# A change to a kernel

A Trainium2 kernel in Tile for eight cores. Each change is traced through the code before it is run; then its result is given, and at the end why.

## The inputs

From the reference program:

~~~python
D_MODEL = 2048
BATCH = 1
SEQ = 512
DEPTH = 1
CHUNK = 64
D_MIX = D_MODEL
D_LRU = D_MIX // 2
D_POOL = D_MIX - D_LRU
LRU_HEADS = 16
LRU_HEAD_DIM = D_LRU // LRU_HEADS
CONV_WIDTH = 4
LRU_C = 8.0
POOL_WINDOWS = (2, 4, 8, 16)
POOL_GROUPS = len(POOL_WINDOWS)
POOL_GROUP_DIM = D_POOL // POOL_GROUPS
D_FF = ((8 * D_MODEL + 3 * 256 - 1) // (3 * 256)) * 256
N_MOD = 6
EPS = 1e-6
kernel_name = "hybrid_rglru_pool_swiglu_adaln"
_drawn_inputs = setup_float32
def setup_float32(seed: int = 0) -> dict:
    key = jax.random.key(0)
    ks = jax.random.split(key, 24)
    f32 = jnp.float32
    nrm = lambda k, shape, s: jax.random.normal(k, shape, f32) * s
    a0 = jax.random.uniform(ks[12], (DEPTH, D_LRU), f32, 0.9, 0.999)
    s0 = a0 ** (1.0 / LRU_C)
    lam = jnp.log(s0) - jnp.log1p(-s0)
    return {
        "x": nrm(ks[0], (BATCH, SEQ, D_MODEL), 1.0),
        "c": nrm(ks[1], (BATCH, D_MODEL), 1.0),
        "w_ada": nrm(ks[2], (DEPTH, D_MODEL, N_MOD * D_MODEL), 0.5 * D_MODEL ** -0.5),
        "b_ada": nrm(ks[3], (DEPTH, N_MOD * D_MODEL), 0.02),
        "g_norm_mix": 1.0 + nrm(ks[4], (DEPTH, D_MODEL), 0.05),
        "w_in": nrm(ks[5], (DEPTH, D_MODEL, 2 * D_LRU + D_POOL), D_MODEL ** -0.5),
        "w_conv": nrm(ks[6], (DEPTH, CONV_WIDTH, D_LRU), CONV_WIDTH ** -0.5),
        "b_conv": nrm(ks[7], (DEPTH, D_LRU), 0.02),
        "w_rg_a": nrm(ks[8], (DEPTH, LRU_HEADS, LRU_HEAD_DIM, LRU_HEAD_DIM), LRU_HEAD_DIM ** -0.5),
        "b_rg_a": nrm(ks[9], (DEPTH, D_LRU), 0.02),
        "w_rg_i": nrm(ks[10], (DEPTH, LRU_HEADS, LRU_HEAD_DIM, LRU_HEAD_DIM), LRU_HEAD_DIM ** -0.5),
        "b_rg_i": nrm(ks[11], (DEPTH, D_LRU), 0.02),
        "lru_lambda": lam,
        "w_pool": nrm(ks[13], (DEPTH, POOL_GROUPS, POOL_GROUP_DIM, POOL_GROUP_DIM), POOL_GROUP_DIM ** -0.5),
        "ls_pool": 1.0 + nrm(ks[14], (DEPTH, POOL_GROUPS, POOL_GROUP_DIM), 0.1),
        "w_out": nrm(ks[15], (DEPTH, D_MIX, D_MODEL), D_MIX ** -0.5),
        "g_norm_ffn": 1.0 + nrm(ks[16], (DEPTH, D_MODEL), 0.05),
        "w_ffn_gate": nrm(ks[17], (DEPTH, D_MODEL, D_FF), D_MODEL ** -0.5),
        "w_ffn_up": nrm(ks[18], (DEPTH, D_MODEL, D_FF), D_MODEL ** -0.5),
        "w_ffn_down": nrm(ks[19], (DEPTH, D_FF, D_MODEL), D_FF ** -0.5),
        "g_norm_final": 1.0 + nrm(ks[20], (D_MODEL,), 0.05),
    }
def setup_float32(seed=0):
    import zlib
    import numpy as np
    out = dict(_drawn_inputs(seed))
    spreads = {}
    factors = {'g_norm_mix': 3.609,
     'b_conv': 4.122,
     'b_rg_a': 25.373,
     'b_rg_i': 8.0,
     'ls_pool': 2.951,
     'g_norm_ffn': 3.991}
    for name, (base, spread) in spreads.items():
        noise = np.random.default_rng([zlib.crc32(name.encode()), seed]).standard_normal(out[name].shape)
        drawn = base * np.exp(spread * noise) if base else spread * noise
        out[name] = __import__('jax').numpy.asarray(drawn.astype(out[name].dtype))
    for name, factor in factors.items():
        out[name] = (out[name] * factor).astype(out[name].dtype)
    return out
def setup_inputs():
    return {k: jnp.asarray(v).astype(jnp.bfloat16) for k, v in setup_float32(0).items()}
~~~

## The kernel

This version passes the check below.

~~~python
import ml_dtypes
import numpy as np
import concourse.bass as bass
from concourse import mybir
from concourse.replica_groups import get_hbm_peer
CORES = ("core_a", "core_b", "hbm")
F = mybir.ActivationFunctionType
A = mybir.AluOpType
BF = mybir.dt.bfloat16
F32 = mybir.dt.float32
EPS = 1e-6
def input_shard_spec():
    last = (None, CORES)
    return {
        "g_norm_mix": last,
        "g_norm_ffn": last,
        "w_conv": (None, None, CORES),
        "b_conv": last,
        "b_rg_a": last,
        "b_rg_i": last,
        "lru_lambda": last,
        "w_rg_a": (None, CORES, None, None),
        "w_rg_i": (None, CORES, None, None),
        "w_pool": (None, ("core_a", "core_b"), None, "hbm"),
        "ls_pool": (None, ("core_a", "core_b"), "hbm"),
        "w_out": (None, None, CORES),
        "w_ffn_gate": (None, None, CORES),
        "w_ffn_up": (None, None, CORES),
        "w_ffn_down": (None, None, CORES),
        "g_norm_final": (CORES,),
    }
def pool_bands():
    out = np.zeros((8, 128, 272), np.float32)
    s = np.arange(128)[:, None]
    t = np.arange(128)[None, :]
    for r in range(8):
        w = 2 ** (r // 2 + 1)
        inside = (s <= t) & (s > t - w)
        out[r, :, 0:128] = inside / np.minimum(t + 1, w) - (s == t)
        out[r, :, 128:256] = inside / w - (s == t)
        t2 = np.arange(16)[None, :] + 128
        out[r, :, 256:272] = (s > t2 - w) / w
    return out.astype(ml_dtypes.bfloat16)
def kernel(tc, ins, outs):
    nc = tc.nc
    out = outs[0][0]
    T = 256
    CUT = 128
    K = 1024
    band_dram = nc.inline_tensor(pool_bands(), name="pool_bands")
    ident_dram = nc.inline_tensor(np.eye(128).astype(ml_dtypes.bfloat16), name="ident128")
    dve, act, pe, pool, sp = nc.vector, nc.scalar, nc.tensor, nc.gpsimd, nc.sync
    E = mybir.EngineType
    X = mybir.AxisListType.X
    with tc.sbuf_pool(name="keep", bufs=1) as keep, \
         tc.sbuf_pool(name="r1", bufs=1) as r1, \
         tc.sbuf_pool(name="r2", bufs=1) as r2p, \
         tc.sbuf_pool(name="r4", bufs=1) as r4, \
         tc.psum_pool(name="ps", bufs=8) as psp, \
         tc.manual_schedule(engines={E.PE, E.Activation, E.DVE, E.Pool, E.SP}):
        def ps_tile(dtype=F32):
            return psp.tile([128, 512 if dtype == F32 else 1024], dtype, tag="ps", name="ps")
        def kt(shape, dtype, name, bufs=None):
            return keep.tile(shape, dtype, name=name, tag=name, bufs=bufs)
        place = {"hst": 40 * K + 2112}
        at = 40 * K + 2112 + 2048
        for n, b in (("xc", 1024), ("gl", 1024), ("tr", 1024), ("ti", 1024), ("a", 1024), ("tn", 1024), ("xcb", 512), ("sq2", 256), ("x1b2", 512)):
            place[n] = at
            at += 2 * b
        place["x1"] = place["xc"]
        def et(shape, dtype, name, bufs=None):
            if name in place:
                return r2p.tile(shape, dtype, name=name, tag=name, bufs=bufs, offset=place[name])
            return kt(shape, dtype, name, bufs)
        st1g = kt([128, 8, 4], F32, "st1g")
        s2g = kt([128, 8, 2], F32, "s2g")
        hg = [r1.tile([128, 8, 2, T], BF, name=f"hg{c}", offset=8 * K * c) for c in range(2)]
        yg = [r2p.tile([128, 8, 2, T], BF, name=f"yg{c}", offset=8 * K * c) for c in range(2)]
        sg = [kt([128, 8, 2], F32, f"sg{c}") for c in range(2)]
        zg = [[kt([128, 8, T], BF, f"zg{c}{j}") for j in range(2)] for c in range(2)]
        xpg = [kt([128, T], BF, f"xpg{c}") for c in range(2)]
        def meet(shared, n):
            return tc.collective(replica_groups=[list(range(8))], shared_outs=[t[:] for t in shared], sems=n)
        AG3 = "R p f -> S p R f"
        AG4 = "R p j f -> S p R j f"
        first = meet([st1g, s2g, *hg, *yg, *sg, *zg[0], *zg[1], *xpg], 14)
        cc = first.__enter__()
        sems = list(cc.sems)
        def gather(dst, src, pat):
            s = sems.pop(0)
            cc.remote_dma_broadcast_einops(dst[:], src[:], remote_sem=s, repeat=pat)
            cc.wait_inc(s, 16, acquire=[dst[:]])
        def pair_send(dst, src):
            s = sems.pop(0)
            for arm in tc.SwitchCoreId([E.Pool], n=128):
                peer = get_hbm_peer(arm.pa)
                cc.remote_dma(dst[:], src[:], remote_sem=s, pid=peer.peer_pid, routing_id=peer.peer_routing_id, dma_engine_mask=peer.peer_dma_mask)
            cc.wait_inc(s, 16, acquire=[dst[:]])
        QUEUE = 2.6
        queued = []
        sync_dep = mybir.DependencyInfo(mybir.DependencyClass.Sync, mybir.DependencyReason.DATA)
        gate = []
        def load(o, i, us=0.76):
            d = sp.dma_start(out=o, in_=i)
            while gate:
                tc.add_manual_dep(d.ins, gate.pop().ins.name, sync_dep, reason="an exchange goes first")
            ahead = 0.0
            for q, t in reversed(queued):
                if ahead >= QUEUE:
                    tc.add_manual_dep(d.ins, q.ins.name, sync_dep, reason="queue depth")
                    break
                ahead += t
            queued.append((d, us))
        wo = r4.tile([128, 16, 256], BF, name="wo", offset=0)
        wov = ins["w_out"][0].rearrange("(k p) m -> p k m", p=128)
        def load_wo(k):
            load(wo[:, k:k + 4, :], wov[:, k:k + 4, :])
        crow = kt([16, 128], BF, "crow")
        prow = kt([13, 128], BF, "prow")
        ident = kt([128, 128], BF, "ident")
        act.dma_start(out=crow[:], in_=ins["c"][0].rearrange("(j p) -> j p", p=128))
        act.dma_start(out=ident[:], in_=ident_dram[:, :])
        epst = kt([128, 1], F32, "epst")
        warm = kt([128, 1], F32, "warm")
        dve.memset(epst[:], EPS)
        act.activation(warm[:], epst[:], F.Tanh)
        pool.dma_start(out=prow[0:4, :], in_=ins["w_conv"][0])
        for i, n in enumerate(("b_conv", "b_rg_a", "b_rg_i", "lru_lambda")):
            (pool if i % 2 else act).dma_start(out=prow[4 + i:5 + i, :], in_=ins[n][:, :])
        act.dma_start(out=prow[8:10, :], in_=ins["g_norm_mix"][0].rearrange("(j p) -> j p", p=128))
        act.dma_start(out=prow[10:12, :], in_=ins["g_norm_ffn"][0].rearrange("(j p) -> j p", p=128))
        pool.dma_start(out=prow[12:13, :], in_=ins["ls_pool"][0])
        wra = kt([128, 128], BF, "wra")
        wri = kt([128, 128], BF, "wri")
        pool.memset(wra[:], 0.0)
        pool.memset(wri[:], 0.0)
        wpl = kt([128, 2, 128], BF, "wpl")
        pid = sp.partition_id()
        xs = kt([128, 4, 256], BF, "xs")
        load(xs[:], ins["x"][0].rearrange("(t p) (r m) -> p t r m", p=128, r=8)[:, :, bass.ds(pid, 1), :].rearrange("p t r m -> p t (r m)"))
        badar = kt([6, 256], BF, "badar")
        bview = ins["b_ada"][0].rearrange("(t r m) -> t r m", t=6, r=8)
        aview = ins["w_ada"][0].rearrange("(k p) (t r m) -> p k t r m", p=128, t=6, r=8)
        ada = {}
        def ada_tile(t):
            if t == 5:
                return kt([128, 16, 256], BF, "ada5")
            return r2p.tile([128, 16, 256], BF, name="ada", tag="ada", bufs=3, offset=16 * K)
        def load_ada_part(t, k):
            load(ada[t][:, k:k + 4, :], aview[:, k:k + 4, t, bass.ds(pid, 1), :].rearrange("p k r m -> p k (r m)"))
        def load_ada(t):
            ada[t] = ada_tile(t)
            for k in range(0, 16, 4):
                load_ada_part(t, k)
        load_ada(1)
        sp.dma_start(out=badar[:], in_=bview[:, bass.ds(pid, 1), :].rearrange("t r m -> t (r m)"))
        load_ada(0)
        win = [r1.tile([128, 16, 128], BF, name=f"win{c}", offset=16 * K + 4 * K * c) for c in range(3)]
        wiv = ins["w_in"][0].rearrange("(k p) (c m) -> p k c m", p=128, m=128)
        def load_win(c, k):
            i = wiv[:, k:k + 4, bass.ds(pid + 8 * c, 1), :]
            load(win[c][:, k:k + 4, :], i.rearrange("p k c m -> p k (c m)"))
        for k in range(0, 16, 4):
            load_win(0, k)
        ones = kt([128, 128], BF, "ones")
        xrb = kt([128, 515], BF, "xrb")
        dve.memset(ones[:], 1.0)
        dve.memset(xrb[:, 0:3], 0.0)
        pt = ps_tile(BF)
        pe.transpose(pt[:, 0:16], crow[:, :], ident[0:16, 0:16])
        pcc = kt([128, 16], F32, "pcc")
        dve.tensor_copy(pcc[:], pt[:, 0:16])
        cth = kt([128, 16], F32, "c_th")
        cact = kt([128, 16], BF, "cact")
        cactf = kt([128, 16], F32, "cactf")
        act.activation(cth[:], pcc[:], F.Tanh, scale=0.5)
        ssq = kt([128, 4], F32, "ssq")
        junk = [kt([128, 256], BF, f"junk{i}") for i in range(2)]
        for t in range(4):
            if t % 2:
                act.activation(junk[1][:], xs[:, t, :], F.Square, accum_out=ssq[:, t:t + 1])
            else:
                dve.scalar_tensor_tensor(junk[0][:], xs[:, t, :], 1.0, xs[:, t, :], op0=A.mult, op1=A.mult, accum_out=ssq[:, t:t + 1])
        dve.scalar_tensor_tensor(cth[:], cth[:], 1.0, pcc[:], op0=A.add, op1=A.mult)
        dve.tensor_scalar(cactf[:], cth[:], 0.5, None, op0=A.mult)
        dve.tensor_scalar(cact[:], cth[:], 0.5, None, op0=A.mult)
        gather(st1g, ssq, AG3)
        for h in range(2):
            q = slice(64 * h, 64 * h + 64)
            pool.dma_start(out=wra[q, q], in_=ins["w_rg_a"][0, h])
            pool.dma_start(out=wri[q, q], in_=ins["w_rg_i"][0, h])
        xsT = kt([128, 2, 512], BF, "xsT")
        for j in range(2):
            p = ps_tile(BF)
            for t in range(4):
                pe.transpose(p[:, 128 * t:128 * t + 128], xs[:, t, 128 * j:128 * j + 128], ident[:])
            act.activation(xsT[:, j, :], p[:, 0:512], F.Copy)
        def rstd_cols(stat, n):
            r = kt([128, 4], F32, "rrow", bufs=3)
            dve.tensor_reduce(r[:, 0:n], stat[:].rearrange("p r t -> p t r"), axis=X, op=A.add)
            act.activation(r[:, 0:n], r[:, 0:n], F.Sqrt, scale=1.0 / 2048, bias=epst[:])
            dve.reciprocal(r[:, 0:n], r[:, 0:n])
            return r
        def rstd_rows(r, n):
            p = ps_tile()
            for i in range(n):
                g = kt([128, 128], BF, "diag", bufs=4)
                dve.tensor_scalar(g[:], ident[:], r[:, i:i + 1], None, op0=A.mult)
                pe.matmul(p[:, 128 * i:128 * i + 128], ones[:], g[:], start=True, stop=True)
            return p
        rcol = rstd_cols(st1g, 4)
        mod = kt([128, 2, 6], F32, "mod")
        gs1 = kt([128, 2], F32, "gs1")
        xn = kt([128, 2, 512], F32, "xn")
        hb = [kt([128, 2, T], BF, f"hb{c}") for c in range(2)]
        def ada_cols(t, p=None, quarters=(0, 4, 8, 12)):
            p = p or ps_tile()
            for k4 in quarters:
                for j in range(2):
                    for k in range(k4, k4 + 4):
                        pe.matmul(p[:, j:j + 1], ada[t][:, k, 128 * j:128 * j + 128], cact[:, k:k + 1], start=k == 0 and j == 0, stop=k == 15 and j == 1)
            if quarters[-1] == 12:
                dve.tensor_tensor(mod[:, :, t], p[:, 0:2], bada[:, :, t], op=A.add)
            return p
        def warm_pe(n):
            p = ps_tile()
            for i in range(n):
                pe.matmul(p[:, 0:256], ones[:], xsT[:, 0, 0:256], start=True, stop=True)
        def norm_in(c):
            for j in range(2):
                dve.tensor_tensor(xn[:, j, T * c:T * c + T], xsT[:, j, T * c:T * c + T], rows[:, T * c:T * c + T], op=A.mult)
        def modulate_in(c, after=None):
            for j in range(2):
                if j and not c:
                    d = act.activation(hb[c][:, j, :], xn[:, j, T * c:T * c + T], F.Identity, scale=gs1[:, j:j + 1], bias=mod[:, j, 0:1])
                else:
                    d = dve.tensor_scalar(hb[c][:, j, :], xn[:, j, T * c:T * c + T], gs1[:, j:j + 1], mod[:, j, 0:1], op0=A.mult, op1=A.add)
                if after:
                    tc.add_manual_dep(d.ins, after.ins.name, sync_dep, reason="later in the queue")
            gather(hg[c], hb[c], AG4)
            return d
        rows = rstd_rows(rcol, 4)
        pt = ps_tile(BF)
        for j in range(2):
            pe.transpose(pt[:, 6 * j:6 * j + 6], badar[:, 128 * j:128 * j + 128], ident[0:6, 0:6])
        bada = kt([128, 2, 6], F32, "bada")
        dve.tensor_copy(bada[:].rearrange("p j t -> p (j t)"), pt[:, 0:12])
        pt = ps_tile(BF)
        pe.transpose(pt[:, 0:13], prow[:, :], ident[0:13, 0:13])
        pc = kt([128, 13], F32, "pc")
        dve.tensor_copy(pc[:], pt[:, 0:13])
        wcv = [pc[:, i:i + 1] for i in range(4)]
        bconv, lam = pc[:, 4:5], pc[:, 7:8]
        sm = kt([128, 16], F32, "sm")
        ab, e, w1, d, eq, ls, s4, n4, ha, hi = [sm[:, i:i + 1] for i in range(10)]
        dve.scalar_tensor_tensor(ab, lam, -1.0, lam, op0=A.mult, op1=A.min)
        norm_in(0)
        ada_cols(1)
        dve.scalar_tensor_tensor(gs1[:], mod[:, :, 1], 1.0, pc[:, 8:10], op0=A.add, op1=A.mult)
        ada_cols(0)
        gate.append(modulate_in(0))
        act.activation(e, ab, F.Exp)
        act.activation(w1, e, F.Ln, bias=1.0)
        act.activation(warm[:], epst[:], F.Tanh)
        for k in range(0, 16, 4):
            load_win(2, k)
        wpv = ins["w_pool"][0, 0].rearrange("(k p) d -> p k d", p=128)
        for i in range(2):
            sp.dma_start(out=wpl[:, i:i + 1, :], in_=wpv[:, bass.ds((pid + i) % 2, 1), :])
        for k in range(0, 16, 4):
            load_win(1, k)
        band = kt([128, 272], BF, "band")
        sp.dma_start(out=band[:], in_=band_dram[bass.ds(pid, 1), :, :].rearrange("r p t -> p (r t)"))
        norm_in(1)
        dve.tensor_scalar(d, e, 1.0, -1.0, op0=A.add, op1=A.add)
        dve.tensor_scalar(eq, d, 0.0, None, op0=A.is_equal)
        dve.tensor_tensor(d, d, eq, op=A.add)
        dve.reciprocal(d, d)
        dve.tensor_tensor(w1, w1, d, op=A.mult)
        dve.tensor_tensor(w1, w1, eq, op=A.add)
        dve.tensor_tensor(w1, w1, e, op=A.mult)
        dve.tensor_scalar(ls, lam, 0.0, None, op0=A.min)
        dve.tensor_tensor(ls, ls, w1, op=A.subtract)
        dve.tensor_scalar(s4, ls, 4.0, None, op0=A.mult)
        dve.tensor_scalar(n4, ls, -4.0, None, op0=A.mult)
        dve.tensor_scalar(ha, pc[:, 5:6], 0.5, None, op0=A.mult)
        dve.tensor_scalar(hi, pc[:, 6:7], 0.5, None, op0=A.mult)
        taps = []
        for i in range(4):
            g = kt([128, 128], BF, f"tap{i}")
            dve.tensor_scalar(g[:], ident[:], wcv[i], None, op0=A.mult)
            taps.append(g)
        warm_pe(23)
        hst = et([128, 512], F32, "hst")
        xpt = kt([128, 4, 128], BF, "xpt")
        xpo = [kt([128, T], BF, f"xpo{c}") for c in range(2)]
        yt = [kt([128, 2, T], BF, f"yt{c}") for c in range(2)]
        def ft(n, dt=F32):
            return et([128, T], dt, n, bufs=2)
        def hk(c, k):
            return hg[c][:, k // 2, k % 2, :]
        def project(c, w, p, ks=range(16)):
            for k in ks:
                pe.matmul(p[:, 0:T], win[w][:, k, :], hk(c, k), start=k == 0, stop=k == 15)
        def pool_tokens(c):
            p = ps_tile()
            for i in range(2):
                for h, x in enumerate((xpo[c], xpg[c])):
                    pe.matmul(p[:, 128 * i:128 * i + 128], x[:, 128 * i:128 * i + 128], wpl[:, h, :], start=h == 0, stop=h == 1)
            act.activation(xpt[:, 2 * c:2 * c + 2, :].rearrange("p t m -> p (t m)"), p[:, 0:256], F.Copy)
        def pool_mix(c, between):
            if c == 0:
                ahead(range(6))
            else:
                between(0)
            p = ps_tile()
            for t in (2 * c, 2 * c + 1):
                b0 = 0 if t == 0 else 128
                o = 128 * (t % 2)
                pe.matmul(p[:, o:o + 128], xpt[:, t, :], band[:, b0:b0 + 128], start=True, stop=t == 0)
                if t:
                    pe.matmul(p[:, o:o + 16], xpt[:, t - 1, :], band[:, 256:272], start=False, stop=True)
            if c == 0:
                ahead(range(6, 14))
            else:
                between(1)
            act.activation(yt[c][:, 1, :], p[:, 0:T], F.Copy, scale=pc[:, 12:13])
        pr = [ps_tile()]
        def ahead(ks):
            if ks[0] == 0:
                pr.append(ps_tile())
            project(1, 0, pr[1], ks)
            if ks[-1] == 15:
                act.activation(xrb[:, 3 + T:3 + 2 * T], pr[1][:, 0:T], F.Copy)
        def mix(c, between):
            lo = 3 + T * c
            pv, q, pg, px = [ps_tile() for _ in range(4)]
            if c == 0:
                project(0, 0, pr[0])
            if c == 0:
                act.activation(xrb[:, lo:lo + T], pr[c][:, 0:T], F.Copy)
            project(c, 2, px, range(5))
            for i in range(4):
                pe.matmul(pv[:, 0:T], taps[i][:], xrb[:, lo - 3 + i:lo - 3 + i + T], start=i == 0, stop=i == 3)
            xc, xcb = ft("xc"), ft("xcb", BF)
            if c == 0:
                act.activation(xcb[:], pv[:, 0:T], F.Identity, bias=bconv)
            else:
                dve.tensor_scalar(xcb[:], pv[:, 0:T], bconv, None, op0=A.add)
            dve.tensor_scalar(xc[:], pv[:, 0:T], bconv, None, op0=A.add)
            project(c, 2, px, range(5, 11))
            pe.matmul(q[:, 0:T], wra[:], xcb[:], start=True, stop=True)
            pe.matmul(q[:, T:2 * T], wri[:], xcb[:], start=True, stop=True)
            project(c, 2, px, range(11, 16))
            (dve.tensor_copy if c else lambda o, i: act.activation(o, i, F.Copy))(xpo[c][:], px[:, 0:T])
            pair_send(xpg[c], xpo[c])
            project(c, 1, pg)
            tr, ti, a, tn, gl = [ft(n) for n in ("tr", "ti", "a", "tn", "gl")]
            x = act.activation(tr[:], q[:, 0:T], F.Tanh, scale=0.5, bias=ha)
            if c == 0:
                gate.append(modulate_in(1, x))
                between()
            act.activation(a[:], tr[:], F.Exp, scale=s4, bias=s4)
            act.activation(tn[:], tr[:], F.Tanh, scale=n4, bias=n4)
            act.activation(ti[:], q[:, T:2 * T], F.Tanh, scale=0.5, bias=hi)
            act.activation(gl[:], pg[:, 0:T], F.Square)
            dve.tensor_tensor(tr[:], a[:], a[:], op=A.mult)
            dve.scalar_tensor_tensor(tn[:], tr[:], 1.0, tn[:], op0=A.add, op1=A.mult)
            dve.scalar_tensor_tensor(ti[:], ti[:], 1.0, xc[:], op0=A.add, op1=A.mult)
            dve.tensor_scalar(gl[:], gl[:], 0.044715 * 0.7978845608028654, 0.7978845608028654, op0=A.mult, op1=A.add)
            dve.tensor_tensor(gl[:], gl[:], pg[:, 0:T], op=A.mult)
            act.activation(gl[:], gl[:], F.Tanh)
            pool_tokens(c)
            dve.scalar_tensor_tensor(gl[:], gl[:], 1.0, pg[:, 0:T], op0=A.add, op1=A.mult)
            act.activation(tn[:], tn[:], F.Sqrt, scale=0.25)
            dve.tensor_tensor(ti[:], ti[:], tn[:], op=A.mult)
            init = 0.0 if c == 0 else hst[:, T - 1:T]
            dve.tensor_tensor_scan(hst[:, T * c:T * c + T], a[:], ti[:], init, A.mult, A.add)
            gate.append(dve.scalar_tensor_tensor(yt[c][:, 0, :], hst[:, T * c:T * c + T], 0.5, gl[:], op0=A.mult, op1=A.mult))
            pool_mix(c, between)
            gather(yg[c], yt[c], AG4)
            if c == 0:
                ahead(range(14, 16))
                act.activation(warm[:], epst[:], F.Tanh)
        def loads_out():
            for k in range(0, 16, 4):
                load_wo(k)
            ada[2] = ada_tile(2)
            for k in (0, 4):
                load_ada_part(2, k)
        mix(0, loads_out)
        load_ada_part(2, 8)
        load_ada_part(2, 12)
        load_ada(4)
        ada[3] = ada_tile(3)
        load_ada_part(3, 0)
        load_ada_part(3, 4)
        x1k = kt([128, 4, 256], BF, "x1k")
        gs2 = kt([128, 2], F32, "gs2")
        sh2 = kt([128, 2], F32, "sh2")
        def out_matmuls(c, j, p, part=range(16)):
            for i in part:
                h, r = i // 8, i % 8
                pe.matmul(p[:, T * j:T * j + T], wo[:, i, 128 * j:128 * j + 128], yg[c][:, r, h, :], start=i == 0, stop=i == 15)
        def out_half(c, j, p, x1, send=True):
            x = et([128, T], F32, "x1", bufs=4)
            dve.scalar_tensor_tensor(x[:], p[:, T * j:T * j + T], mod[:, j, 2:3], xsT[:, j, T * c:T * c + T], op0=A.mult, op1=A.add)
            q = et([128, T], BF, "sq2", bufs=2)
            act.activation(q[:], x[:], F.Square)
            z = kt([128, T], BF, f"z{c}{j}")
            d = dve.tensor_scalar(z[:], x[:], gs2[:, j:j + 1], None, op0=A.mult)
            if send:
                gather(zg[c][j], z, AG3)
            x1.append((x, q, z))
            return d
        def out_stats(c, x1):
            st = kt([128, 2], F32, f"st{c}")
            p = ps_tile()
            for i in range(2):
                for j in range(2):
                    pe.matmul(p[:, i:i + 1], x1[j][1][:, 128 * i:128 * i + 128], ones[:, 0:1], start=j == 0, stop=j == 1)
            d = dve.tensor_copy(st[:], p[:, 0:2])
            gather(sg[c], st, AG3)
            return d
        def out_tokens(c, x1):
            b = et([128, 2, T], BF, "x1b2", bufs=1)
            for j in range(2):
                act.activation(b[:, j, :], x1[j][0][:], F.Copy)
            p = ps_tile(BF)
            for i in range(2):
                for j in range(2):
                    pe.transpose(p[:, 256 * i + 128 * j:256 * i + 128 * j + 128], b[:, j, 128 * i:128 * i + 128], ident[:])
            act.activation(x1k[:, 2 * c:2 * c + 2, :].rearrange("p t m -> p (t m)"), p[:, 0:512], F.Copy)
        def norm_rows(c):
            p = rstd_rows(rstd_cols(sg[c], 2), 2)
            rb = kt([128, T], BF, f"rb{c}")
            act.activation(rb[:], p[:, 0:T], F.Copy)
            return rb
        def norm_tile(c, k, rb):
            h = zg[c][k // 8][:, k % 8, :]
            dve.tensor_tensor(h, h, rb[:], op=A.mult)
            dve.tensor_scalar(h, h, s2g[:, k % 8, k // 8:k // 8 + 1], None, op0=A.add)
        def gu_w(k, m):
            g, i = gu[k]
            return g[:, i, 128 * m:128 * m + 128]
        def zk(c, k):
            return zg[c][k // 8][:, k % 8, :]
        po, pq, p1, p2 = [ps_tile() for _ in range(4)]
        def out_first(stage):
            if stage == 0:
                ada_cols(2)
            else:
                out_matmuls(0, 0, po, range(6))
        mix(1, out_first)
        out_matmuls(0, 0, po, range(6, 16))
        ada_cols(4)
        dve.scalar_tensor_tensor(gs2[:], mod[:, :, 4], 1.0, pc[:, 10:12], op0=A.add, op1=A.mult)
        xa = []
        for k in (8, 12):
            load_ada_part(3, k)
        gate.append(out_half(0, 0, po, xa))
        out_matmuls(0, 1, pq)
        out_half(0, 1, pq, xa, False)
        out_matmuls(1, 0, p1, range(8))
        s_gate = out_stats(0, xa)
        gather(zg[0][1], xa[1][2], AG3)
        bgt2 = kt([1, 256], BF, "bgt2")
        sp.dma_start(out=bgt2[:], in_=bview[5:6, bass.ds(pid, 1), :].rearrange("t r m -> t (r m)"))
        gfr = kt([1, 256], BF, "gfr")
        sp.dma_start(out=gfr[:], in_=ins["g_norm_final"][:].rearrange("(o m) -> o m", o=1))
        guv = [ins[n][0].rearrange("(r j p) f -> p j r f", j=2, p=128) for n in ("w_ffn_gate", "w_ffn_up")]
        gu = []
        def load_gu(k, a, b):
            for h in range(2):
                load(gu[k + a][0][:, a:b, 704 * h:704 * h + 704], guv[h][:, k // 8, k % 8 + a:k % 8 + b, :], 0.53 * (b - a))
        for k in range(0, 16, 2):
            g = r1.tile([128, 2, 1408], BF, name=f"gu{k}", offset=2816 * (14 - k))
            gu += [(g, 0), (g, 1)]
            if k:
                load_gu(k, 0, 2)
                continue
            load_gu(0, 0, 1)
            gate.append(s_gate)
            load_gu(0, 1, 2)
            out_matmuls(1, 0, p1, range(8, 16))
            ada_cols(3)
            gate.append(dve.tensor_copy(sh2[:], mod[:, :, 3]))
            gather(s2g, sh2, AG3)
        load_ada(5)
        dn = kt([128, 8, 5, 256], BF, "dn")
        dnh = kt([128, 4, 256], BF, "dnh")
        dv = ins["w_ffn_down"][0].rearrange("(r f) d -> r f d", r=8)
        for h in range(2):
            load(dnh[64 * h:64 * h + 64], dv[h::2, 640:704].rearrange("r p d -> p r d"), 0.4)
        for r in range(8):
            load(dn[:, r], dv[r, 0:640].rearrange("(j p) d -> p j d", p=128))
        out_matmuls(1, 1, p2, range(10))
        rb = norm_rows(0)
        out_matmuls(1, 1, p2, range(10, 16))
        for k in range(4):
            norm_tile(0, k, rb)
        acc = [ps_tile() for _ in range(6)]
        def acc_half(m):
            return acc[m][:, 0:T] if m < 6 else acc[m - 6][:, T:2 * T]
        for k in range(16):
            for m in (5, 0, 6, 1, 7, 2, 8, 3, 9, 4, 10):
                pe.matmul(acc_half(m), gu_w(k, m), zk(0, k), start=k == 0 and m < 6, stop=k == 15 and m >= 5)
            if k == 1:
                xb = []
                for j in range(2):
                    out_half(1, j, (p1, p2)[j], xb)
                for kk in range(4, 8):
                    norm_tile(0, kk, rb)
            if k == 2:
                out_stats(1, xb)
                for kk in range(8, 16):
                    norm_tile(0, kk, rb)
            if k == 3:
                out_tokens(0, xa)
            if k == 5:
                out_tokens(1, xb)
            if k == 9:
                rb1 = norm_rows(1)
                for kk in range(16):
                    norm_tile(1, kk, rb1)
        first.__exit__(None, None, None)
        act.activation(warm[:], epst[:], F.Silu)
        gt2 = kt([128, 256], F32, "gt2")
        gfb = kt([128, 256], F32, "gfb")
        acc5 = kt([128, 256], F32, "acc5")
        a5h, a5l = [kt([128, 256], BF, f"a5{i}") for i in range(2)]
        def gt2_sums(ks):
            for k in ks:
                if k:
                    dve.scalar_tensor_tensor(acc5[:], ada[5][:, k, :], cactf[:, k:k + 1], acc5[:], op0=A.mult, op1=A.add)
                else:
                    dve.tensor_scalar(acc5[:], ada[5][:, k, :], cactf[:, k:k + 1], None, op0=A.mult)
        def gt2_rows():
            dve.tensor_copy(a5h[:], acc5[:])
            dve.tensor_tensor(a5l[:], acc5[:], a5h[:], op=A.subtract)
            p = ps_tile()
            pe.matmul(p[:, 0:256], ones[:], a5h[:], start=True, stop=False)
            pe.matmul(p[:, 0:256], ones[:], a5l[:], start=False, stop=False)
            pe.matmul(p[:, 0:256], ones[0:1, :], bgt2[:], start=False, stop=True)
            pe.matmul(p[:, 256:512], ones[0:1, :], gfr[:], start=True, stop=True)
            dve.tensor_copy(gt2[:], p[:, 0:256])
            dve.tensor_copy(gfb[:], p[:, 256:512])
        fh, fg = [], []
        for c, o in ((0, 16 * K), (1, 0)):
            fh.append(r2p.tile([128, 8, T], BF, name=f"fh{c}", offset=o))
            fg.append([r2p.tile([128, 8, T], BF, name=f"fg{c}_{j}", offset=(o + 4 * K * (j + 1)) if c == 0 or j < 3 else 4 * K * (10 + j - 3)) for j in range(5)])
        og = [[r2p.tile([128, 8, 256], BF, name=f"og{t}", offset=48 * K + 4 * K * t)] for t in range(3)]
        og.append([r2p.tile([128, 8, n], BF, name=f"og3{n}", offset=o) for n, o in ((CUT, 60 * K), (256 - CUT, 60 * K + 16 * CUT))])
        osg = [kt([128, 8, 1 if t < 3 else 2], F32, f"osg{t}") for t in range(4)]
        second = meet([*fg[0], *fg[1], fh[0][0:64], fh[1][0:64], *sum(og, []), *osg], 21)
        cc = second.__enter__()
        sems = list(cc.sems)
        def gate_silu(pgate, n=128):
            g = keep.tile([n, T], BF, name="fsil", tag=f"fsil{n}", bufs=3 if n == 128 else 1)
            act.activation(g[:], pgate, F.Silu)
            return g
        def multiply(c, j, g, lo, hi):
            n = 64 if j == 5 else 128
            f = keep.tile([n, T], BF, name="fo", tag="fo", bufs=3)
            dve.tensor_tensor(f[0:64, :], g[0:64, :], lo[64:128, :], op=A.mult)
            if j < 5:
                dve.tensor_tensor(f[64:128, :], g[64:128, :], hi[0:64, :], op=A.mult)
            gather(fh[c][0:64] if j == 5 else fg[c][j], f, AG3)
        def pair_halves(c):
            dve.tensor_copy(fh[c][64:128, 0:8:2, :], fh[c][0:64, 1:8:2, :])
        g5 = gate_silu(acc[5][0:64, 0:T], 64)
        for j in range(5):
            g = gate_silu(acc[j][:, 0:T])
            multiply(0, j, g, acc[5][:, 0:T] if j == 0 else acc[j - 1][:, T:2 * T], acc[j][:, T:2 * T])
        multiply(0, 5, g5, acc[4][:, T:2 * T], None)
        prev = None
        for j in (5, 0, 1, 2, 3, 4):
            p = ps_tile()
            for h, m in ((0, 5),) if j == 5 else ((0, j), (1, 6 + j)):
                for k in range(16):
                    pe.matmul(p[:, T * h:T * h + T], gu_w(k, m), zk(1, k), start=k == 0, stop=k == 15)
            if j == 4:
                gt2_rows()
            if j == 5:
                g5 = gate_silu(p[0:64, 0:T], 64)
                prev = p[:, 0:T]
            else:
                g = gate_silu(p[:, 0:T])
                multiply(1, j, g, prev, p[:, T:2 * T])
                prev = p[:, T:2 * T]
            if j == 5 or j < 3:
                gt2_sums(range(4 * (j + 1) % 24, 4 * (j + 1) % 24 + 4))
            if j == 1:
                pair_halves(0)
        multiply(1, 5, g5, prev, None)
        act.activation(warm[:], epst[:], F.Sqrt)
        def down(t):
            c, i = t // 2, t % 2
            ts = slice(128 * i, 128 * i + 128)
            cols = [slice(0, 256)] if t < 3 else [slice(0, CUT), slice(CUT, 256)]
            x2 = kt([128, 256], F32, "x2", bufs=2)
            o = kt([128, 256], BF, "ot", bufs=2)
            s = kt([128, len(cols)], F32, f"fs{t}")
            for h, m in enumerate(cols):
                p = ps_tile()
                n = 0
                for j in range(5):
                    for r in range(8):
                        pe.matmul(p[:, m], fg[c][j][:, r, ts], dn[:, r, j, m], start=n == 0, stop=False)
                        n += 1
                for r in range(4):
                    pe.matmul(p[:, m], fh[c][:, 2 * r, ts], dnh[:, r, m], start=False, stop=r == 3)
                if t in (1, 2):
                    final(t - 1)
                elif h:
                    finish = final(2)
                dve.tensor_tensor(x2[:, m], p[:, m], gt2[:, m], op=A.mult)
                dve.tensor_tensor(x2[:, m], x2[:, m], x1k[:, t, m], op=A.add)
                act.activation(junk[0][:, m], x2[:, m], F.Square, accum_out=s[:, h:h + 1])
                d = dve.tensor_tensor(o[:, m], x2[:, m], gfb[:, m], op=A.mult)
                if h == len(cols) - 1:
                    gather(osg[t], s, AG3)
                gather(og[t][h], o[:, m], AG3)
            if t == 3:
                finish(d)
            if t == 0:
                pair_halves(1)
        def final(t):
            r = kt([128, 1], F32, f"fr{t}")
            dve.tensor_reduce(r[:], osg[t][:].rearrange("p r o -> p (r o)"), axis=X, op=A.add)
            act.activation(r[:], r[:], F.Sqrt, scale=1.0 / 2048, bias=epst[:])
            dve.reciprocal(r[:], r[:])
            o = r4.tile([128, 2048], BF, name="ofin", tag="ofin", bufs=2, offset=0)
            rows = slice(128 * t, 128 * t + 128)
            if t < 3:
                src = og[t][0][:].rearrange("p r m -> p (r m)")
                dve.tensor_scalar(o[:, 0:1280], src[:, 0:1280], r[:], None, op0=A.mult)
                act.activation(o[:, 1280:2048], src[:, 1280:2048], F.Copy, scale=r[:])
                if t == 2:
                    def finish(after):
                        d = sp.dma_start(out=out[rows, :], in_=o[:])
                        tc.add_manual_dep(d.ins, after.ins.name, sync_dep, reason="the last exchange goes first")
                    return finish
                sp.dma_start(out=out[rows, :], in_=o[:])
            else:
                ov = o[:].rearrange("p (r m) -> p r m", r=8)
                act.activation(ov[:, 4:8, 0:CUT], og[t][0][:, 4:8, :], F.Copy, scale=r[:])
                dve.tensor_scalar(ov[:, 0:4, 0:CUT], og[t][0][:, 0:4, :], r[:], None, op0=A.mult)
                dve.tensor_scalar(ov[:, 0:4, CUT:256], og[t][1][:, 0:4, :], r[:], None, op0=A.mult)
                sp.dma_start(out=out[rows, 0:1024], in_=o[:, 0:1024])
                dve.tensor_scalar(ov[:, 4:8, CUT:256], og[t][1][:, 4:8, :], r[:], None, op0=A.mult)
                act.dma_start(out=out[rows, 1024:2048], in_=o[:, 1024:2048])
        for t in range(4):
            down(t)
        final(3)
        second.__exit__(None, None, None)
~~~

## The check

Each version is built for the chip and then run in the instruction-level simulator with its race detector on. The run must end, and the outputs must be finite and agree with the reference within bounds. A version can fail by a data race, a semaphore race, a deadlock, NaN or inf, wrong values, a read of memory that it has not written, or a refusal by the build. The simulator fills memory that was never written with NaN and refuses most reads of bytes that still belong to an earlier tile. Tile gives a tile its slot at its first write; tiles of one tag take their slots in the order in which the code first writes them, while other ready work may be reordered; a deadlock over slots is found when the kernel is built.

## Change 1, to the kernel above

~~~diff
--- before.py
+++ after.py
@@ -198,8 +198,8 @@
         def rstd_cols(stat, n):
             r = kt([128, 4], F32, "rrow", bufs=3)
             dve.tensor_reduce(r[:, 0:n], stat[:].rearrange("p r t -> p t r"), axis=X, op=A.add)
-            act.activation(r[:, 0:n], r[:, 0:n], F.Sqrt, scale=1.0 / 2048, bias=epst[:])
-            dve.reciprocal(r[:, 0:n], r[:, 0:n])
+            dve.tensor_scalar(r[:, 0:n], r[:, 0:n], 1.0 / 2048, EPS, op0=A.mult, op1=A.add)
+            pool.tensor_scalar(r[:, 0:n], r[:, 0:n], -0.5, None, op0=A.pow)
             return r
         def rstd_rows(r, n):
             p = ps_tile()
@@ -372,7 +372,7 @@
             act.activation(gl[:], gl[:], F.Tanh)
             pool_tokens(c)
             dve.scalar_tensor_tensor(gl[:], gl[:], 1.0, pg[:, 0:T], op0=A.add, op1=A.mult)
-            act.activation(tn[:], tn[:], F.Sqrt, scale=0.25)
+            pool.tensor_scalar(tn[:], tn[:], 0.25, 0.5, op0=A.mult, op1=A.pow)
             dve.tensor_tensor(ti[:], ti[:], tn[:], op=A.mult)
             init = 0.0 if c == 0 else hst[:, T - 1:T]
             dve.tensor_tensor_scan(hst[:, T * c:T * c + T], a[:], ti[:], init, A.mult, A.add)
@@ -381,7 +381,6 @@
             gather(yg[c], yt[c], AG4)
             if c == 0:
                 ahead(range(14, 16))
-                act.activation(warm[:], epst[:], F.Tanh)
         def loads_out():
             for k in range(0, 16, 4):
                 load_wo(k)
~~~

### Trace

1. The hunks in order.
   - `rstd_cols`: the ACT Sqrt and the DVE reciprocal on `r[:, 0:n]` (tag `rrow`, F32, bufs=3) become a DVE mult/add and a Pool `pow` with exponent -0.5.
   - `mix`: the ACT Sqrt on `tn` (F32 [128, 256], bufs=2) becomes a Pool mult/pow in place.
   - `mix` tail: the dummy `act.activation(warm[:], epst[:], F.Tanh)` for c == 0 goes.
   - No shape, tag, PSUM bank or explicit semaphore changes.

2. Is the algebra of `rstd_cols` the same? Before: 1/sqrt(sum/2048 + EPS). After: DVE gives sum·(1/2048) + EPS, then ^(-0.5). The sum is of squares, so the base is at least 1e-6. No NaN and no scale change. `EPS` is a module constant, 1e-6. Closed.

3. Is the algebra of `tn` the same? Before: sqrt(0.25·tn). After: (tn·0.25)^0.5, with op0 before op1. Can the base be negative? `lam` gives `ls` = log sigmoid, negative, so `n4` > 0. `tn = Tanh(n4·tr + n4)` with tr ≥ -1 has an argument ≥ 0. Then `(a² + 1)·tn` is nonnegative. At tr = -1 the argument is 0 and 0^0.5 = 0. A product with `a² + 1` cannot turn negative. Values stay finite.

4. Are the operands legal for Pool? The Trainium skill's PSUM page bars GpSimd from PSUM. `r` comes from `kt`, the `keep` SBUF pool; `tn` comes from `ft`, `r2p` in SBUF. Both are F32 with immediates. `pg` and `q`, which are in PSUM, stay with DVE and ACT. Whether `pow` exists in the Pool form of `tensor_scalar` the Trainium skill does not say; the Q7 cores run software kernels for each opcode, so this remains a modest risk.

5. Who orders Pool against its neighbours? For `r`: `tensor_reduce` (DVE), `tensor_scalar` (DVE), Pool pow, then the DVE `tensor_scalar(g[:], ident[:], r[:, i:i + 1]...)`. All accesses go through the tile, so each edge gets a semaphore, including DVE to DVE. For `tn`: ACT Tanh, DVE product, Pool, then DVE `ti·tn`. Each is a tracked cross-engine edge. Consecutive Pool instructions are not a barrier between cores, but each pow is one in-place elementwise op whose input comes from DVE. No race.

6. Can the in-order Pool queue deadlock, since it also issues sends?
   - First `rstd_cols`: pow needs `st1g` from all cores. `gather(st1g, ssq, AG3)` stands before it in every core's code. The `wra`/`wri` DMAs also stand before it. `gather(hg[0])` comes after and is not needed by it.
   - mix(0): before pow stand `pair_send(xpg[0])` and the `hg[1]` gather from `modulate_in(1, x)`. These need `xpo[0]`, `xn` and ACT `tr`, none of which needs pow. Pow needs `tn`, made from `q`, which needs only the c = 0 projection. The gate on `yt[0]` holds an SP load; Pool waits for no such load here.
   - mix(1): before pow stands `gather(yg[0], yt[0])`, which needs `xpt` from `xpg[0]`, sent before by the peer, and `ahead` on `hg[1]`, also sent before. `pair_send(xpg[1])` follows, then pow.
   - `norm_rows(0)`: pow needs `sg[0]`, gathered in `out_stats(0, xa)` before it. The intervening `zg[0][1]` gather needs `ada_cols(4)` and the `s2g` gather needs `ada_cols(3)`, whose weights are loaded earlier. No load is gated on this pow.
   - `norm_rows(1)` at k == 9: `sg[1]` is gathered at k == 2.
   Each wait points to sends earlier in the code. No cycle.

7. Slots: `rrow` has three calls (rows, c = 0, c = 1) and three slots. `tn` is allocated twice with bufs=2, so nothing rotates. Its bytes start at 43072 + 2048 + five tags of 2048 = 55360 and run to 57408. `og[1]` is at 53248 to 57344, in the second meeting. Does a remote write meet the new Pool access? Pool's `tn` access is an accessor of the tile, and the reader `dve.tensor_tensor(ti[:], ti[:], tn[:])` follows it; the release depends on both, and `second` is entered afterwards. Closed.

8. Does removing the warm Tanh lose anything? `warm` has no reader. The first Tanh on it stays, as do Silu and Sqrt. Table loads are placed before each activation that needs one, so only time is affected. `epst` is still written by `dve.memset(epst[:], EPS)` and is still read by `final`.

9. Precision: F32 results in both places, no accumulation in low precision. A pow in fp32 differs from sqrt plus reciprocal by rounding only, far below the bf16 steps that follow.

10. Weighing: no fault found. The riskiest new access is Pool's in-place pow on `tn`, closed by its SBUF placement and by the tracked DVE producer and `ti·tn` consumer. The residual risks are a build refusal of `pow` on Pool and an unforeseen stall of the send queue. The forecast is a pass.

Verdict before the run: it passes the check (chance of passing: 86 in 100).

### Result

The version was refused by the build.

~~~text
AssertionError: tensor_scalar on nc.gpsimd: op0=pow and op1=bypass must each be one of bypass, add, subtract, mult, max, min, is_equal, is_gt, is_ge, is_le, is_lt, the Pool engine's TENSOR_SCALAR op set (neuron-cc: NCC_IXCG966 "Instruction engine check failed (Pool)"; a bit-vector op pair is a Vector-engine-only form there, NCC_IBIR766). not_equal and the bit-vector ops run on nc.vector.tensor_scalar; divide, pow, mod and abs_max on neither engine's tensor_scalar
~~~

## Why change 1 failed

Another version passed the same check. Against the failing version:

~~~diff
--- before.py
+++ after.py
@@ -135,6 +135,10 @@
         pool.memset(wra[:], 0.0)
         pool.memset(wri[:], 0.0)
         wpl = kt([128, 2, 128], BF, "wpl")
+        mhalf = kt([128, 4], F32, "mhalf")
+        halfs = kt([128, T], F32, "halfs")
+        pool.memset(mhalf[:], -0.5)
+        pool.memset(halfs[:], 0.5)
         pid = sp.partition_id()
         xs = kt([128, 4, 256], BF, "xs")
         load(xs[:], ins["x"][0].rearrange("(t p) (r m) -> p t r m", p=128, r=8)[:, :, bass.ds(pid, 1), :].rearrange("p t r m -> p t (r m)"))
@@ -199,7 +203,7 @@
             r = kt([128, 4], F32, "rrow", bufs=3)
             dve.tensor_reduce(r[:, 0:n], stat[:].rearrange("p r t -> p t r"), axis=X, op=A.add)
             dve.tensor_scalar(r[:, 0:n], r[:, 0:n], 1.0 / 2048, EPS, op0=A.mult, op1=A.add)
-            pool.tensor_scalar(r[:, 0:n], r[:, 0:n], -0.5, None, op0=A.pow)
+            pool.tensor_tensor(r[:, 0:n], r[:, 0:n], mhalf[:, 0:n], op=A.pow)
             return r
         def rstd_rows(r, n):
             p = ps_tile()
@@ -372,11 +376,11 @@
             act.activation(gl[:], gl[:], F.Tanh)
             pool_tokens(c)
             dve.scalar_tensor_tensor(gl[:], gl[:], 1.0, pg[:, 0:T], op0=A.add, op1=A.mult)
-            pool.tensor_scalar(tn[:], tn[:], 0.25, 0.5, op0=A.mult, op1=A.pow)
+            pool.tensor_tensor(tn[:], tn[:], halfs[:], op=A.pow)
             dve.tensor_tensor(ti[:], ti[:], tn[:], op=A.mult)
             init = 0.0 if c == 0 else hst[:, T - 1:T]
             dve.tensor_tensor_scan(hst[:, T * c:T * c + T], a[:], ti[:], init, A.mult, A.add)
-            gate.append(dve.scalar_tensor_tensor(yt[c][:, 0, :], hst[:, T * c:T * c + T], 0.5, gl[:], op0=A.mult, op1=A.mult))
+            gate.append(dve.scalar_tensor_tensor(yt[c][:, 0, :], hst[:, T * c:T * c + T], 0.25, gl[:], op0=A.mult, op1=A.mult))
             pool_mix(c, between)
             gather(yg[c], yt[c], AG4)
             if c == 0:
~~~

The message names `tensor_scalar on nc.gpsimd` with `op0=pow and op1=bypass`. That pair is the line in `rstd_cols`: `pool.tensor_scalar(r[:, 0:n], r[:, 0:n], -0.5, None, op0=A.pow)`, which passes no `op1`, hence the bypass. `rcol = rstd_cols(st1g, 4)` makes it the first such call traced, so the build stops there. The second new line, `pool.tensor_scalar(tn[:], tn[:], 0.25, 0.5, op0=A.mult, op1=A.pow)`, breaks the same rule through `op1` but is never reached.

The deciding rule comes from the message: Pool's `tensor_scalar` accepts only bypass, add, subtract, mult, max, min and the listed comparisons, and pow is on neither engine's `tensor_scalar`.

The repair cures it. Both calls become `pool.tensor_tensor(..., op=A.pow)`, whose exponents come from the new tiles `mhalf` (-0.5) and `halfs` (0.5), filled by `pool.memset`. A `tensor_tensor` has no scalar step for the 0.25. Since sqrt(0.25·tn) = 0.5·sqrt(tn) and the scan is linear in `ti` with a start of 0 and a carried state, `hst` doubles; the factor in `yt` therefore drops from 0.5 to 0.25, which restores the value.

On a chip. The build refuses this version, so no program exists and nothing reaches a chip.

The trace in hindsight. Step 4 reached the right place and asked the right question, then left it as "a modest risk". It checked memory and dtype, said that the Trainium skill does not state whether `pow` exists in the Pool form, and leaned on "the Q7 cores run software kernels for each opcode". That software dispatches opcodes does not show that this opcode takes this ALU operation. Step 10 then took the in-place access to `tn` as the riskiest one and closed it by SBUF placement and tracked neighbours, which say nothing about the operation. It did name a build refusal of `pow` on Pool, but only as a residual risk, and still forecast a pass.

The printed code offered a warning: no compute instruction on `pool` in the passing kernel other than `pool.memset`, and no `A.pow` on any engine. Both new lines thus rested on an engine and operation pair with no support, and that should have moved the chance well below 86.

Step 6 places `pair_send(xpg[1])` after the `yg[0]` gather and before the pow of mix(1); that order matches the code and does not affect the result. The algebra in steps 2 and 3 holds.

To carry over. When a change moves arithmetic to the Pool engine, check each ALU operation of `tensor_scalar` against that engine's set, in which pow is absent; SBUF placement and a legal dtype do not settle it.
